# A change to a kernel

A Trainium2 kernel in Tile. Each change is traced through the code before it is run; then its result is given, and at the end why.

## The inputs

From the reference program:

~~~python
D_MODEL = 1024
BATCH = 1
SEQ = 2048
DEPTH = 1
GRID_W = 64
CTX_LEN = 256
D_MIX = D_MODEL
F_WIDTH = D_MIX // 4
N_FGROUPS = 4
FGROUP_DIM = F_WIDTH // N_FGROUPS
SSD_WIDTH = D_MIX - F_WIDTH
SSD_HEAD_DIM = 64
SSD_HEADS = SSD_WIDTH // SSD_HEAD_DIM
SSD_GROUPS = 4
HEADS_PER_GROUP = SSD_HEADS // SSD_GROUPS
D_STATE = 128
BC_WIDTH = SSD_GROUPS * D_STATE
CONV_DIM = SSD_WIDTH + 2 * BC_WIDTH
D_CONV = 7
CHUNK = 128
XBC_OFF = F_WIDTH + SSD_WIDTH
IN_WIDTH = XBC_OFF + CONV_DIM + 2 * SSD_HEADS
D_FF = -(-8 * D_MODEL // (3 * 256)) * 256
N_MOD = 6
EPS = 1e-6
kernel_name = 'fourier_ssd_hybrid_prefix_block'
_drawn_inputs = setup_inputs
def setup_inputs(seed: int = 0) -> dict:
    key = jax.random.key(seed)
    ks = jax.random.split(key, 24)
    nrm = lambda k, shape, fan_in: jax.random.normal(k, shape, jnp.float32) * fan_in ** -0.5
    gain = lambda k, n: 1.0 + 0.05 * jax.random.normal(k, (DEPTH, n), jnp.float32)
    dt0 = jnp.exp(jax.random.uniform(ks[10], (DEPTH, 2, SSD_HEADS), jnp.float32)
                  * (math.log(0.1) - math.log(0.001)) + math.log(0.001))
    return {
        'x': jax.random.normal(ks[0], (BATCH, SEQ, D_MODEL), jnp.float32),
        'c': jax.random.normal(ks[1], (BATCH, D_MODEL), jnp.float32),
        'ctx': jax.random.normal(ks[2], (BATCH, CTX_LEN, D_MODEL), jnp.float32),
        'c_ctx': jax.random.normal(ks[3], (D_MODEL,), jnp.float32),
        'w_ada': nrm(ks[4], (DEPTH, D_MODEL, N_MOD * D_MODEL), D_MODEL),
        'b_ada': 0.01 * jax.random.normal(ks[5], (DEPTH, N_MOD * D_MODEL), jnp.float32),
        'g_pre_mix': gain(ks[6], D_MODEL),
        'g_post_mix': gain(ks[7], D_MODEL),
        'g_pre_ffn': gain(ks[8], D_MODEL),
        'g_post_ffn': gain(ks[9], D_MODEL),
        'w_in': nrm(ks[11], (DEPTH, D_MODEL, IN_WIDTH), D_MODEL),
        'conv_w': nrm(ks[12], (DEPTH, CONV_DIM, D_CONV), D_CONV),
        'conv_b': 0.01 * jax.random.normal(ks[13], (DEPTH, CONV_DIM), jnp.float32),
        'dt_bias': dt0 + jnp.log(-jnp.expm1(-dt0)),
        'a_log': jnp.log(jax.random.uniform(ks[14], (DEPTH, 2, SSD_HEADS), jnp.float32, 1.0, 16.0)),
        'd_skip': 1.0 + 0.1 * jax.random.normal(ks[15], (DEPTH, SSD_HEADS), jnp.float32),
        'g_ssd': gain(ks[16], SSD_WIDTH),
        'w_out': nrm(ks[17], (DEPTH, D_MIX, D_MODEL), D_MIX),
        'w_gate': nrm(ks[18], (DEPTH, D_MODEL, D_FF), D_MODEL),
        'w_up': nrm(ks[19], (DEPTH, D_MODEL, D_FF), D_MODEL),
        'w_down': nrm(ks[20], (DEPTH, D_FF, D_MODEL), D_FF),
    }
def setup_inputs(seed=0):
    import zlib
    import numpy as np
    out = dict(_drawn_inputs(seed))
    spreads = {}
    factors = {'ctx': 5.439, 'c_ctx': 3.494, 'b_ada': 3.351, 'conv_b': 8.0, 'd_skip': 27.769}
    for name, (base, spread) in spreads.items():
        noise = np.random.default_rng([zlib.crc32(name.encode()), seed]).standard_normal(out[name].shape)
        drawn = base * np.exp(spread * noise) if base else spread * noise
        out[name] = __import__('jax').numpy.asarray(drawn.astype(out[name].dtype))
    for name, factor in factors.items():
        out[name] = (out[name] * factor).astype(out[name].dtype)
    return out
~~~

## The kernel

This version passes the check below. Parts that the changes do not touch are left out, as marked.

~~~python
import heapq
import math
from contextlib import ExitStack
from types import SimpleNamespace
import numpy as np
import concourse.bass as bass
import concourse.tile as tile
from concourse import mybir
from concourse._compat import with_exitstack
F32 = mybir.dt.float32
F32R = mybir.dt.float32r
BF16 = mybir.dt.bfloat16
# ... lines 13 to 17 left out
P = 128
D = 1024
KD = D // P
SEQ = 2048
CTX = 256
NCH = SEQ // P
# ... lines 24 to 27 left out
NH = 12
HD = 64
# ... lines 30 to 59 left out
class Pace:
# ... lines 61 to 79 left out
    def step(self, chain):
        self.t = chain.t
        wait = next(chain.gen, self)
        chain.done = wait is self
# ... lines 84 to 92 left out
    def drain(self, *chains):
        self.forced += 1
        for chain in chains:
            while not chain.done:
                issued = self.issued
                self.step(chain)
                if self.issued == issued and not chain.done and self.heap:
                    other = heapq.heappop(self.heap)[2]
                    if not other.done:
                        if other is not chain:
# ... lines 103 to 131 left out
def fourier_ssd_block(ctx, tc, a):
    nc = tc.nc
    pace = Pace()
    V, S, G, T = (Paced(e, n, pace) for e, n in
# ... lines 136 to 153 left out
    wp = ctx.enter_context(tc.tile_pool(name="wp", bufs=2))
    gs = ExitStack()
    cq = gs.enter_context(tc.tile_pool(name="cq", bufs=1))
    g_ = gs.enter_context(tc.tile_pool(name="g", bufs=2))
# ... lines 158 to 165 left out
    def act(slot, dt=F32R, shape=(P, KD, 512)):
# ... lines 167 to 170 left out
        raw = wp.tile(shape, F32, tag="raw", name="raw", bufs=4)
        dma(raw, src)
        return raw
    def wparts(raw, shape, engine=V, first=None, pool=wp, tags=("hi", "lo")):
# ... lines 175 to 177 left out
        engine.tensor_tensor(lo, raw, hi.bitcast(F32), op=ALU.subtract)
# ... lines 179 to 181 left out
    def rsqrt_steps(ssq, n, scale, out):
# ... lines 183 to 186 left out
        G.tensor_tensor(y, ms, mhalf[:, 0:n], op=ALU.pow)
# ... lines 188 to 194 left out
    def steps(gen, n=99):
        for _ in range(n):
            if next(gen, 0) == 0:
                return
# ... lines 199 to 209 left out
    def load_rows(pool, src, tags=("xt",) * 4):
        xt = []
        for t, rows in enumerate(src):
            xx = pool.tile([P, D], F32, tag=tags[t], name="xt", bufs=4 if tags[t] == "xt" else 2)
            dma(xx, rows)
            xt.append(xx)
        return xt
    def norm_steps(pool, xt, junk="v"):
        n = len(xt)
        ssq = pool.tile([P, 4], F32, tag="ssq", name="ssq")
        for t in range(n):
            jk = pool.tile([P, D], BF16, tag=junk, name="junk")
            S.activation(jk, xt[t], AF.Square, accum_out=ssq[:, t : t + 1])
            yield
        rs = []
        for _ in rsqrt_steps(ssq[:, 0:n], n, 1.0 / D, rs):
            yield
        for t in range(n):
            V.tensor_scalar(xt[t], xt[t], rs[0][:, t : t + 1], None, ALU.mult)
            yield
    def modulate_steps(pool, xt, hi, lo, scol, shcol, psum, tags=("v",), share=False, ks=range(KD)):
        n = len(xt)
        w = n * P
        for k in ks:
            ps = psum()
            for t in range(n):
                T.transpose(ps[:, t * P : (t + 1) * P], xt[t][:, k * P : (k + 1) * P], ident)
# ... lines 237 to 239 left out
            (G if share and k % 4 in (1, 2) else V).tensor_tensor(lo[:, k, 0:w], v[:, 0:w], hi[:, k, 0:w].bitcast(F32),
                                                        op=ALU.subtract)
# ... lines 242 to 270 left out
    def ada_load(half, kb):
        src = w_ada[kb * P : (kb + 1) * P, 0 : 2 * D].rearrange("p (q h c) -> h p q c", q=2, h=2)
# ... lines 273 to 295 left out
    mods_d = [scratch(f"mod{i}", [1, D]) for i in range(4)]
    def ada_steps():
        for i in range(4):
            acc = g_.tile([P, D], F32, tag="adacc", name="adacc", bufs=1)
            for kb in range(KD):
                wa = wp.tile([P, D], F32, tag="raw", name="adaw", bufs=4)
                dma(wa, w_ada[kb * P : (kb + 1) * P, (2 + i) * D : (3 + i) * D])
                yield 4.0
                while pace.window is False:
# ... lines 305 to 308 left out
                else:
                    S.activation(wa, wa, AF.Copy, scale=ccol[:, kb : kb + 1])
                    G.tensor_tensor(acc, acc, wa, op=ALU.add)
                yield 2.0
            br = wp.tile([1, D], F32, tag="raw", name="br", bufs=4)
            yield 2.0
            dma(br, a["b_ada"][:, (2 + i) * D : (3 + i) * D])
# ... lines 316 to 320 left out
            if i != 1:
                gr = wp.tile([1, D], F32, tag="raw", name="gr", bufs=4)
# ... lines 323 to 347 left out
    def project(w, acts, half=None, beside=None):
        ps = mm()
        for i, act_i in enumerate(acts):
            for k in range(KD):
# ... lines 352 to 354 left out
                if k == 5 and act_i[2] == 512:
                    pace.window = pace.window is not None
# ... lines 357 to 361 left out
    def dt_section(acts, sec):
# ... lines 363 to 396 left out
        V.tensor_tensor(z, u, z, op=ALU.mult)
        yield
        V.tensor_tensor(u, z, z, op=ALU.mult)
# ... lines 400 to 411 left out
        V.tensor_tensor(v3(da), v3(dt), b24(aneg), op=ALU.mult)
# ... lines 413 to 420 left out
        V.tensor_tensor(z, ps[:, n24 : 2 * n24], ac, op=ALU.subtract)
# ... lines 422 to 427 left out
        if sec < 2:
# ... lines 429 to 433 left out
            V.tensor_tensor(lda[:, c0 : c0 + nch, :].rearrange("p c h -> p (c h)"), u, ac, op=ALU.subtract)
# ... lines 435 to 441 left out
    def conv(ps, n, row, j, res):
# ... lines 443 to 451 left out
        for k in (2, 4, 1, 5, 0, 6):
# ... lines 453 to 455 left out
            while convs[0] is not u:
# ... lines 457 to 504 left out
    def weighted(ci, d, xt):
        xd = g_.tile([P, NH * HD], F32, tag="xd", name="xd", bufs=1)
        G.tensor_tensor(heads(xd), heads(xt), hb(scs[:, ci, d * NH : (d + 1) * NH]), op=ALU.mult)
        return xd
    def chunk_state(ci, d, xd, bt, h_prev, h, ahead=None):
        es = slice(d * NH, (d + 1) * NH)
        if h_prev is not None:
            G.tensor_tensor(heads(h), heads(h_prev), hb(hdec[:, ci, es]), op=ALU.mult)
        yield
        for hh in range(2):
# ... lines 515 to 520 left out
            if h_prev is None:
# ... lines 522 to 532 left out
    def load_tok(c):
        sec, i = (2, c - NCH) if c >= NCH else divmod(c, 8)
        xt = g_.tile([P, NH * HD], F32, tag="l_x", name="l_x")
        dma(xt, xtok_d[sec][i])
        bt = g_.tile([P, BB * P], F32, tag="l_b", name="l_b")
        dma(bt, btok_d[sec][i])
        return xt, bt
    def scan_steps(sec):
        if sec == 2:
            x0, b0 = load_tok(NCH)
            x1, b1 = load_tok(NCH + 1)
# ... lines 544 to 546 left out
            xd = yield from chunk_state(NCH, 0, xd, b0, None, hf, (NCH + 1, 0, x1))
            xd = yield from chunk_state(NCH + 1, 0, xd, b1, hf, hstate["f"], (NCH + 1, 1, x1))
# ... lines 549 to 572 left out
    def butterfly(dst, src, pool):
        s = pool[:, 0:2, :]
        d = pool[:, 2:4, :]
        G.tensor_tensor(d, src[:, 0:2, :], src[:, 2:4, :], op=ALU.subtract)
# ... lines 577 to 579 left out
        V.tensor_tensor(dst(2), s[:, 0, :], s[:, 1, :], op=ALU.subtract)
        re, im = slice(0, P), slice(P, 2 * P)
        V.tensor_tensor(dst(1)[:, re], d[:, 0, re], d[:, 1, im], op=ALU.add)
        V.tensor_tensor(dst(1)[:, im], d[:, 0, im], d[:, 1, re], op=ALU.subtract)
        V.tensor_tensor(dst(3)[:, re], d[:, 0, re], d[:, 1, im], op=ALU.subtract)
        V.tensor_tensor(dst(3)[:, im], d[:, 0, im], d[:, 1, re], op=ALU.add)
        yield
    def fourier_steps():
        tt = act("B", F32, (P, 4, 4, 256))
        wk = act("B", F32, (P, 4, 4, 256))
        for fb in range(2):
# ... lines 591 to 611 left out
                        turned.append((xx, tm, tn, math.sin(th)))
                    yield from spare()
                    for xx, tm, tn, ci in turned:
                        V.scalar_tensor_tensor(xx[:, 0:P], tn[:, P : 2 * P], -ci, tm[:, 0:P], ALU.mult, ALU.add)
                        V.scalar_tensor_tensor(xx[:, P : 2 * P], tn[:, 0:P], ci, tm[:, P : 2 * P], ALU.mult, ALU.add)
                    yield
            fo = wk[:, 0:2].rearrange("p a b c -> p (a b c)")
            fov = fo.rearrange("p (l q r) -> p r q l", q=4, r=4)
            for p in range(4):
                kf = g_.tile([P, 4, 2, P], F32, tag="xt", name="kf", bufs=4)
                dma(kf, a["k_f"][:, p])
                gg = g_.tile([P, 4, 256], F32, tag="xt", name="gg", bufs=4)
                yield from butterfly(lambda q: gg[:, q, :], tt[:, p], wk[:, 3])
                yield 0.3
                ps = bank()
                for q in range(4):
                    for i in range(2):
                        T.matmul(ps[:, q * P : (q + 1) * P], gg[:, q, i * P : (i + 1) * P], kf[:, q, i, :],
                                 start=i == 0, stop=i == 1)
                S.copy(fov[:, p], ps.rearrange("p (q l) -> p q l", q=4))
                yield
            put(fT_d[fb], fo)
    def group(kind, sec):
        return [(kind, j, sec) for j in range({"z": ZB, "u": 2, "x": XB, "B": BB, "C": CB}[kind])]
    c_, light = group("B", 2) + group("x", 2), group("z", 0)[4:] + group("u", 0)
    blocks = group("z", 0)[:4] + [("dt", 0, 2)]
    for i, blk in enumerate(light + group("B", 0)):
        blocks += c_[i : i + 1] + [blk]
    blocks += c_[8:]
    x_ = group("x", 0)
    blocks += x_[:5] + [("dt", 0, 0)] + x_[5:] + group("C", 0)
    u_, b_, x_, z_ = group("u", 1), group("B", 1), group("x", 1), group("z", 1)
    cl = group("C", 1)
    blocks += u_ + [("dt", 0, 1)] + b_ + x_
    blocks += [cl[0], z_[0], cl[1], z_[1], cl[2], cl[3]] + z_[2:]
    def modulated(sec, xt, slot, *how):
        s = 1 if sec == 2 else 0
        hi, lo = act(slot), act(slot)
        return (hi, lo, len(xt) * P), modulate_steps(g_, xt, hi, lo, scc[:, s, :], shc[:, s, :], *how)
    wraw, wq = {}, {}
    def want(bi):
        if bi < len(blocks) and blocks[bi][0] != "dt":
            kind, j, sec = blocks[bi]
            c0 = off[kind] + j * P
            wraw[bi] = wload(w_in[:, :, c0 : c0 + P], [P, KD, P])
    def split(bi, *engines, **where):
        if bi in wraw:
            wq[bi] = wparts(wraw.pop(bi), [P, KD, P], *engines, **where)
        yield
    PAIRS = ((3, 2), (1, 0))
    NJ = NF // 2
    GATE_UP = (w_gate, w_up)
    TOGETHER = ((0, 0), (0, NJ - 1), (1, 0))
    def sequence(p, j):
        if (p, j) in TOGETHER:
            return [(m, i) for i in (0, 4, 2, 1, 3, 6, 5) for m in range(2)]
        return [(m, i) for m in range(2) for i in range(7)]
    stream = [("a", p, j, m, i) for p in range(2) for j in range(NJ) for m, i in sequence(p, j)]
    stream += [("d", p, i, f, None) for p in range(2) for i in range(7) for f in range(NJ)]
    quads, sums, ready = {}, {}, {}
    pos = [0, 0]
    quarters, last_use = [], {}
    for n, (kind, p, j, m, i) in enumerate(stream):
        if kind == "a":
            for h in {0: (0,), 1: (0, 1), 2: (0,), 3: ()}.get(i, (1,)):
                if (j + NJ * p, m, h) not in last_use:
                    quarters.append((j + NJ * p, m, h))
                last_use[j + NJ * p, m, h] = n
    def quad_load():
        j, m, h = quarters[len(quads)]
        c = 256 * (j % NJ)
        quads[j, m, h] = wload(GATE_UP[m][:, 4 * h : 4 * h + 4, c : c + 256], [P, 4, 256])
    def quad(j, m, r, h):
# ... lines 685 to 707 stand in the diff
        if kind == "d":
            return down_parts(p, j, m)
        j += NJ * p
        src = weight_block(j, m, i)
        w = wp.tile([P, 2, 4, P], F32R, tag=("hi", "lo")[pos[1] % 2], name="wa")
        S.copy(w[:, 0], src)
        V.tensor_tensor(w[:, 1], src, w[:, 0].bitcast(F32), op=ALU.subtract)
        while len(quads) < len(quarters) and last_use[quarters[len(quads) - 4]] <= pos[1]:
            quad_load()
        return w
    ORDER = ((1, 2, 6, 7, 4, 5, 3), (1, 6, 7, 4, 5, 3, 2))
    PIECE = {1: 0, 2: 1, 4: 2, 5: 3, 6: 4, 7: 5, 3: 6}
    SHARE = (("A", (11, 0), (11, 1)), ("A", (21, 0), (21, 1)), ("q", (11, 2), (22, 2)), ("B", (21, 2), (12, 2)),
             ("C", (12, 0), (12, 1)), ("B", (22, 0), (22, 1))), \
            (("C", (11, 0), (11, 1)), ("A", (12, 0), (12, 1)), ("B", (11, 2), (12, 2)), ("A", (22, 0), (22, 1)),
             ("q", (22, 2), (21, 2)), ("B", (21, 0), (21, 1)))
    wblock = {}
    def qslot(shape, dt=F32):
        return ff.p3.tile(list(shape), dt, tag="q", name="slot")
    def down_load(p, blk, g):
        tag, *share = next(e for e in SHARE[p] if (blk, g) in e)
        if (p, share[0]) not in wblock:
            shape = (P, 2, 4, 512)
            place = qslot(shape) if tag == "q" else act(tag, F32, shape)
            for e in range(2):
                wblock[p, share[e]] = place[:, e]
        n = min(4, NJ - 4 * g)
        k, c = blk // 10 - 1, blk % 10 - 1
        dma(wblock[p, (blk, g)][:, 0:n], w_down[:, k, 4 * g : 4 * g + n, c * 512 : (c + 1) * 512])
    hraw, hpos = {}, [0, 0]
    def hidden_loads(ahead):
        while hpos[0] < min(hpos[1] + ahead + 1, 14 * ((NJ + 1) // 2)):
            pi, f2 = divmod(hpos[0], (NJ + 1) // 2)
            p, i = divmod(pi, 7)
            n = min(2, NJ - 2 * f2)
            raw = wp.tile([P, 2, 512], F32, tag="raw", name="hraw", bufs=4)
            dma(raw[:, 0:n], hgate_d[p][f2][:, 0:n, PIECE[ORDER[p][i]]])
            hraw[pi, f2] = raw
            hpos[0] += 1
    def down_parts(p, i, f):
        hpos[1] = (7 * p + i) * ((NJ + 1) // 2) + f // 2
        hidden_loads(3 if f % 2 == 0 else 2)
        def block(b):
            return wblock[p, (b, f // 4)][:, f % 4]
        def temp():
            return ta[0].tile([P, 512], F32, tag="ws", name="wt", bufs=4)
        def sub(engine, out, x, y):
            engine.tensor_tensor(out, x, y, op=ALU.subtract)
            return out
        i_ = ORDER[p][i]
        if i_ in (1, 5):
            src = block(11)
        elif i_ in (2, 3):
            src = block({2: 21, 3: 22}[i_])
        elif i_ == 6:
            sub(G, block(11), block(12), block(11))
            src = sub(V, temp(), block(22), block(11))
        elif i_ == 7:
            src = sub(G, temp(), block(22), block(12))
        else:
            src = sub(G, temp(), block(11), block(22))
            V.tensor_tensor(src, src, block(21), op=ALU.add)
        w = wp.tile([P, 2, 512], F32R, tag=("hi", "lo")[pos[1] % 2], name="wd")
        S.copy(w[:, 0], src)
        sub(V, w[:, 1], src, w[:, 0].bitcast(F32))
        raw = hraw[7 * p + i, f // 2][:, f % 2]
        tag, bufs = (("xt", 2), ("sg", 3))[pos[1] // 2 % 2]
        h = ta[0].tile([P, 2, 512], F32R, tag=tag, name="hd", bufs=bufs)
        S.copy(h[:, 0], raw)
        sub(V, h[:, 1], raw, h[:, 0].bitcast(F32))
        return w, h
    def fetch(n):
        while pos[1] < min(pos[0] + n, len(stream)):
# ... lines 781 to 786 left out
    x2_d = [scratch(f"x2{c}", [P, D]) for c in range(NCH)]
# ... lines 788 to 790 left out
    def chunk_loads(c, fourier=True):
        ch = SimpleNamespace(c=c)
        s, i = divmod(c, 8)
        cs = slice(i * P, (i + 1) * P)
        ch.xt, ch.bt = load_tok(c)
        ch.hf = g_.tile([P, NH * HD], F32, tag="lh", name="l_h", bufs=1)
        dma(ch.hf, hin_d[c])
        ch.bT = g_.tile([P, BB, P], F32, tag="v", name="l_bT")
        dma(ch.bT, bT_d[s].rearrange("g n q -> n g q")[:, :, cs])
        ch.cT = g_.tile([P, CB, P], F32, tag="l_cT", name="l_cT")
        dma(ch.cT, cT_d[s].rearrange("g n q -> n g q")[:, :, cs])
        off = g_.tile([P, D], F32, tag="u", name="off")
        ch.off = off[:, 0 : NH * HD]
        ch.fch = off[:, NH * HD :].rearrange("p (j q) -> p j q", j=2)
# ... lines 805 to 813 left out
        ch.sz = g_.tile([P, ZB, P], F32, tag="tok", name="l_sz")
# ... lines 815 to 819 left out
    def decay_loads(ch):
        s, i = divmod(ch.c, 8)
        av = acs_d[s][i * 24 : (i + 1) * 24].rearrange("(d h) q -> d h q", d=2)
        ch.ab = []
        for g in range(NG):
            ab = g_.tile([P, 2, HPG, P], F32, tag="xt", name="ab", bufs=4)
# ... lines 826 to 828 left out
    def fourier_split(ch):
        ch.yh = wp.tile([P, KD, P], F32R, tag="hi", name="yh")
        ch.yl = wp.tile([P, KD, P], F32R, tag="lo", name="yl")
        S.copy(ch.yh[:, 0:2, :], ch.fch)
        G.tensor_tensor(ch.yl[:, 0:2, :], ch.fch, ch.yh[:, 0:2, :].bitcast(F32), op=ALU.subtract)
    def state_prep(ch):
        ch.h = hs["b"]
        if ch.c > 0:
            ch.xd = weighted(ch.c, 1, ch.xt)
            hs["b"] = new_h()
            G.tensor_tensor(heads(hs["b"]), heads(ch.h), hb(hdec[:, ch.c, NH:]), op=ALU.mult)
# ... lines 840 to 844 left out
        ch.sc = g_.tile([P, NG, P], F32, tag="sc", name="sc")
        S.copy(ch.sc.rearrange("p g q -> p (g q)"), ps)
        dg = g_.tile([P, NG, P], F32, tag="v", name="dg")
        ch.ds = g_.tile([P, NG], F32, tag="ds", name="ds")
# ... lines 849 to 852 left out
        ch.offb = g_.tile([P, NH * HD], F32, tag="adacc", name="offb", bufs=1)
# ... lines 854 to 882 left out
    def skip_terms(ch):
        dq = g_.tile([P, NH], F32, tag="dq", name="dq")
        V.tensor_tensor(dq.rearrange("p (g r) -> p g r", r=HPG), dtb1[:, ch.c, :].rearrange("p (g r) -> p g r", r=HPG),
                        ch.ds.unsqueeze(2).to_broadcast([P, NG, HPG]), op=ALU.mult)
        V.tensor_tensor(dq, dq, dsk, op=ALU.add)
        yield
        xq = g_.tile([P, NH * HD], F32, tag="xd", name="xq", bufs=1)
        G.tensor_tensor(heads(xq), heads(ch.xt), hb(dq), op=ALU.mult)
        yield
        V.tensor_tensor(ch.offb, ch.offb, xq, op=ALU.add)
        yield
    def decay_shift(ch, g):
        for d in range(2):
            for r in range(HPG):
                e = d * NH + g * HPG + r
                S.activation(ch.ab[g][:, d, r, :], ch.ab[g][:, d, r, :], AF.Identity, bias=lda[:, ch.c, e : e + 1])
    def decay_pick(ch, g):
        w = ch.ab[g][:, 1]
        V.copy_predicated(w, tri[0].bitcast(I32).unsqueeze(1).to_broadcast([P, HPG, P]), ch.ab[g][:, 0])
        S.activation(w, w, AF.Exp)
    def decay_scores(ch, g):
        w = ch.ab[g][:, 1]
        V.tensor_tensor(w, w, ch.sc[:, g, :].unsqueeze(1).to_broadcast([P, HPG, P]), op=ALU.mult)
    def weights(ch):
        decay_shift(ch, 0)
        yield
        for g in range(NG):
            if g + 1 < NG:
                decay_shift(ch, g + 1)
            decay_pick(ch, g)
            yield
            if g > 0:
                decay_scores(ch, g - 1)
                yield
        decay_scores(ch, NG - 1)
        yield
    def outputs_mm(ch):
        ch.yT = pair().rearrange("p a b -> p (a b)")
        for o in (ch.off, ch.offb):
            for j in range(XB):
                T.matmul(ch.yT[:, j * P : (j + 1) * P], o[:, j * P : (j + 1) * P], ident,
                         start=o is ch.off and j % 4 == 0, stop=False, is_transpose=True)
        for h in range(NH):
            T.matmul(ch.yT[(h % 2) * HD : (h % 2 + 1) * HD, (h // 2) * P : (h // 2 + 1) * P],
                     ch.xt[:, h * HD : (h + 1) * HD], ch.ab[h // HPG][:, 1, h % HPG, :],
                     start=False, stop=h in (6, 7, NH - 2, NH - 1))
    def gate(ch):
        ch.yg = g_.tile([P, ZB, P], F32, tag="acc", name="yg")
        V.tensor_tensor(ch.yg.rearrange("p j q -> p (j q)"), ch.yT[:, 0 : ZB * P],
                        ch.sz.rearrange("p j q -> p (j q)"), op=ALU.mult)
        S.copy(ch.yh[:, 2:, :], ch.yg)
    def gate_split(ch):
        V.tensor_tensor(ch.yl[:, 2:, :], ch.yg, ch.yh[:, 2:, :].bitcast(F32), op=ALU.subtract)
        ch.sq = ch.off.rearrange("p (j q) -> p j q", j=ZB)
        S.activation(ch.sq, ch.yg, AF.Square)
    def square_sums(ch):
        sq = ch.sq
        V.tensor_tensor(sq[:, 0:3], sq[:, 0:3], sq[:, 3:6], op=ALU.add)
        V.tensor_tensor(sq[:, 0], sq[:, 0], sq[:, 1], op=ALU.add)
        V.tensor_tensor(sq[:, 0], sq[:, 0], sq[:, 2], op=ALU.add)
    def out_mm(ps, ch, ks, n, of=None):
        of = of or ks
        for k in ks:
            for j, (a_, w_) in enumerate(((ch.yh, wo_hi[n]), (ch.yl, wo_hi[n]), (ch.yh, wo_lo[n]))):
                T.matmul(ps[:, n, :], a_[:, k, :], w_[:, k, :], start=k == of[0] and j == 0,
                         stop=k == of[-1] and j == 2)
    def fourier_mm(ch):
        ch.pf = mm()
        for n in range(2):
            out_mm(ch.pf, ch, (0, 1), n)
    def fourier_out(ch):
        if ch.c > 0:
            ch.o = wp.tile([P, D], F32, tag="raw", name="o", bufs=4)
        S.copy(ch.o, ch.pf.rearrange("p a b -> p (a b)"))
    def group_norm(ch):
        ps = bank()
# ... lines 959 to 967 stand in the diff
        return rsqrt_steps(sq, 1, 1.0 / D, ch.r2)
    def mix_scale(ch):
        V.scalar_tensor_tensor(ch.o, ch.o, ch.r2[0], hs["gmix"], ALU.mult, ALU.mult)
    def residual_load(ch):
        if ch.c > 0:
            ch.xr = wp.tile([P, D], F32, tag="raw", name="xr", bufs=4) if ch.c > 2 else g_.tile([P, D], F32, tag="acc", name="xr")
        dma(ch.xr, x_d[ch.c * P : (ch.c + 1) * P, :])
    def residual(ch, engine):
        engine.tensor_tensor(ch.xr, ch.xr, ch.o, op=ALU.add)
        dma(x2_d[ch.c], ch.xr)
    def tile_norm(t, pair, xf, pool, tag, bufs):
        r, q = divmod(t, 4)
        xn = pool.tile([P, D], F32, tag=tag, name="xn", bufs=bufs)
        dma(xn, x2_d[4 * pair[r] + 3 - q])
        sq = sm.tile([P, 1], F32, tag="sq2", name="sq2", bufs=2)
        jk = xf[r][:, :, (3 - q) * P : (4 - q) * P]
        yield
        S.activation(jk, xn.rearrange("p (k q) -> p k q", k=KD), AF.Square, accum_out=sq)
        yield
        rs = rsqrt_cols(sq, 1, 1.0 / D)
        yield
        V.tensor_scalar(xn, xn, rs, None, ALU.mult)
        normed[t] = xn
    def tile_modulate(t, xn, xf, psum, n):
        r, q = divmod(t, 4)
        out = xf[r][:, :, (3 - q) * P : (4 - q) * P]
        for kk in range(0, KD, n):
            ps = psum()
            for k in range(n):
                T.transpose(ps[:, k * P : (k + 1) * P], xn[:, (kk + k) * P : (kk + k + 1) * P], ident)
            yield
            for k in range(n):
                S.activation(out[:, kk + k, :], ps[:, k * P : (k + 1) * P], AF.Identity,
                             bias=mcol[:, kk + k : kk + k + 1], scale=mcol[:, 8 + kk + k : 9 + kk + k])
    normed, third = {}, []
    def third_sum(xf, t):
        if t > 3:
            x = xf[1][:, :, (7 - t) * P : (8 - t) * P]
            V.tensor_tensor(x[:, 0:4], x[:, 4:8], x[:, 0:4], op=ALU.subtract)
    def norms():
        for t in sorted(prep):
            steps(prep[t], 1)
    EARLY = 4
    TILE_AT = (13, 12, 10, 9, 7, 6, 4, 3)
    prep = {}
    last_sz = []
    def chunk_front(ch):
        state_prep(ch)
        yield 2.0
        steps(scores(ch))
        yield
        yield from state_terms(ch)
        yield
        yield from skip_terms(ch)
    def chunk_step(c, ch, nx, pv):
        if nx:
            state_prep(nx)
        outputs_mm(ch)
        if nx:
            decay_loads(nx)
            gate_load(nx)
        r2 = mix_out(pv) if pv else idle
        w = st = sk = score = idle
        if nx:
            score = scores(nx)
            next(score)
            w, st, sk = weights(nx), state_terms(nx), skip_terms(nx)
        gate(ch)
        steps(score)
        gate_split(ch)
        steps(r2)
        if third:
            third_sum(xf, third.pop())
# ... lines 1041 to 1049 left out
        if pv:
            mix_scale(pv)
            residual(pv, G)
# ... lines 1053 to 1058 left out
        ch.py = mm()
# ... lines 1060 to 1081 left out
            prep[t] = tile_norm(t, PAIRS[0], xf, *((wp, "raw", 4) if t % 2 else (g_, "acc", 2)))
            next(prep[t])
        out_mm(ch.py, ch, range(2 + EARLY, KD), 1, range(2, KD))
    def last_step(ch, pv):
# ... lines 1086 to 1088 left out
        r2 = mix_out(pv)
        square_sums(ch)
        steps(r2)
        mix_scale(pv)
        residual(pv, V)
# ... lines 1094 to 1097 left out
        ch.py = mm()
# ... lines 1099 to 1102 left out
        raw = wp.tile([P, 2, 512], F32, tag="raw", name="wo", bufs=4)
        dma(raw, w_out[2 * kp * P : 2 * (kp + 1) * P, n * 512 : (n + 1) * 512].rearrange("(k p) c -> p k c", p=P))
        return raw
    def load_wo(n, slot):
        wo_hi.append(act(slot))
        wo_lo.append(act(slot))
        for kp in range(KD // 2):
            raw = wo_raw.pop(0) if n else wo_load(n, kp)
            for kk in range(2):
# ... lines 1112 to 1114 left out
                V.scalar_tensor_tensor(wo_lo[n][:, k, :], raw[:, kk, :], g, wo_hi[n][:, k, :].bitcast(F32),
                                       ALU.mult, ALU.subtract)
# ... lines 1117 to 1123 left out
    def post_mix_rows():
        hs["gmix"] = g_.tile([P, D], F32, tag="dtp", name="gmix", bufs=1)
# ... lines 1126 to 1144 left out
    with tc.manual_schedule(engines=ordered):
# ... lines 1146 to 1158 left out
        for k in range(KD):
# ... lines 1160 to 1167 left out
            if k in (1, 5):
                steps(split(k // 5, G))
# ... lines 1170 to 1184 left out
        def modulate0(k):
# ... lines 1186 to 1188 left out
            (G if k % 2 else V).tensor_tensor(lo0[:, k], v, hi0[:, k].bitcast(F32), op=ALU.subtract)
        pz = [mm(), mm()]
        nm1, nm2 = norm_steps(g_, xt1, "sc"), norm_steps(g_, xt2, "sc")
        for bi in first:
            for k in range(4):
# ... lines 1194 to 1196 left out
                if q in (3, 5):
                    steps(split(q // 2 + 1, (V, G)[q // 4], pool=g_, tags=("u", "acc")))
# ... lines 1199 to 1236 left out
        for bi in first:
            for k in range(KD):
                if bi == 0:
                    steps(nm2, 3)
                if bi == 1:
                    steps(m02, 1)
                    if k == 1:
                        S.copy(w48[:, :, 0:24], dtraw)
                        V.tensor_tensor(w48[:, :, 24:48], dtraw, w48[:, :, 0:24].bitcast(F32), op=ALU.subtract)
# ... lines 1246 to 1254 left out
        nblk = len(blocks)
        plain = [bi for bi in range(nblk) if blocks[bi][0] != "dt"]
# ... lines 1257 to 1260 left out
        def section_chain(i, slot_free):
            xt = load_rows(g_, section_rows(1, i))
            yield 7.0
            yield from norm_steps(g_, xt, "sc")
# ... lines 1265 to 1267 left out
            chain = [pace.start(modulate_steps(g_, xt, hi, lo, scc[:, 0, :], shc[:, 0, :], bank, ("v",), True, range(o, KD, 2)))
# ... lines 1269 to 1274 left out
        def settled(kinds, sec):
            return all(b in chains and chains[b].done for b in range(2, nblk) if blocks[b][0] in kinds and blocks[b][2] == sec)
        def finish_block(bi, ps):
            kind, j, sec = blocks[bi]
            live = [chains[b] for b in plain if b in chains and not chains[b].done and (blocks[b][2] == 2) == (sec == 2)]
            pace.drain(*live[:-1])
            two = after(bi, 2)
            brief = two < nblk and any(blocks[b][2] == 2 for b in (after(bi, 1), two))
            splits[two] = pace.start(split(two, *((V, V) if brief and blocks[two][2] != 2 else (V,) if brief else (G,))))
# ... lines 1284 to 1292 left out
        first1 = min(b for b in plain if blocks[b][2] == 1)
        bi = 4
        while bi < nblk:
            kind, j, sec = blocks[bi]
            if kind == "dt":
                pace.drain(*[chains[b] for b in chains if blocks[b][0] == "dt"])
# ... lines 1299 to 1314 left out
                want(after(bi, 3))
                pz = [mm(), mm()]
                pace.drain(splits[b1])
                for i, b in ((0, bi), (0, b1), (1, bi), (1, b1)):
                    if i == 1 and b == bi:
                        pace.drain(prep1[1])
                    for k in range(KD):
                        project_step(pz[b - bi], wq[b], acts[1][i], i, k)
                        pace.due()
                    if i == 1:
                        finish_block(b, pz[b - bi])
                fnet = pace.start(when(lambda: settled("u", 1), fourier_steps()))
                bi += 2
                continue
            if bi == plain[-3]:
                pace.window = None
                pace.drain(ada)
                pace.drain(*[chains[b] for b in chains if blocks[b][0] != "z"], scan[1])
                begin_outputs()
                pend.append(chunk_loads(NCH - 1, False))
                front = pace.start(chunk_front(pend[0]), 5.0)
                wts = pace.start(when(lambda: fnet.done, late_steps()), 1.0)
            if bi == plain[-2]:
                pace.hurry = True
            if bi == plain[-1]:
                pace.due()
                pace.drain(fnet, front, wts)
                pace.drain(*late)
                wo1 = load_wo(1, "C")
            if after(bi, 1) == first1:
                ps = project(wq.pop(bi), acts[sec], lambda: begun.update({1: True}))
            elif bi == plain[-1]:
                ps = project(wq.pop(bi), acts[sec], beside=wo1)
            else:
                ps = project(wq.pop(bi), acts[sec])
            finish_block(bi, ps)
            if kind == "x" and j == XB - 1:
                scan[sec] = pace.start(when(lambda sec=sec: settled("xB", sec), scan_steps(sec)), 8.0)
            bi += 1
        fourier_split(pend[0])
        pace.window = None
        pace.drain(chains[plain[-1]], chains[plain[-2]])
        wo_rest.append(wo1)
        post_mix_rows()
        xf = [act("A", F32) for _ in range(2)]
        ch, pv = pend[0], None
        gate_load(ch)
        nx = chunk_loads(NCH - 2)
        ff = SimpleNamespace()
        def feed_forward(ch, r1):
            gs.close()
            ff.p3 = ctx.enter_context(tc.tile_pool(name="p3", bufs=3, reuse_waits="tile"))
            ta.append(ctx.enter_context(tc.tile_pool(name="ta", bufs=2, reuse_waits="tile")))
            ff.x = xs0 = Blocks(xf)
            xs0.parts(0)
            fetch(1)
            steps(r1)
            xs0.parts(4)
            rows = ff.p3.tile([P, 4, D], F32, tag="q", name="rows")
            hs["gmix"], ch.xr, ch.o = (rows[:, i] for i in range(3))
            dma(hs["gmix"], mods_d[0].rearrange("a d -> (a d)").partition_broadcast(P))
            residual_load(ch)
            fourier_out(ch)
            quad_load()
            fetch(2)
        hgate_d = [[scratch(f"hg{p}{j}", [P, 2, 7, 512]) for j in range((NJ + 1) // 2)] for p in range(2)]
        def slot(i):
            tag = "qBBCqqC"[i]
            if tag == "q":
                return ff.p3.tile([P, 2, 4, 512], F32R, tag="q", name="slot")
            return act(tag, F32R, (P, 2, 4, 512))
        def mbank(tag):
            return ff.pac.tile([P, 512], F32, tag=tag, name="m" + tag, bufs=1)
# ... lines 1388 to 1402 stand in the diff
                V.tensor_tensor(sl[:, 1], src, sl[:, 0].bitcast(F32), op=ALU.subtract)
        def gate_up(p, blocks, step, last):
            late = idle
            for j in range(NJ):
                together = (p, j) in TOGETHER
                if together:
                    step(99)
                bb = mm()
                b1 = [bb[:, m, :] for m in range(2)]
                sg = None
                st = [SimpleNamespace(b={}) for _ in range(2)]
                for m, i in sequence(p, j):
                    s = st[m]
                    if i in (1, 2, 3):
                        s.b[i] = mbank(({1: "m2", 2: "m0", 3: "m2"}, {1: "t", 2: "m1", 3: "t"})[m][i] if together else f"m{i - 1}")
                    ps = b1[m] if i in (0, 4) else s.b[{5: 2, 6: 3}.get(i, i)]
                    w, x = next_w(), blocks.slots[i]
                    for k in range(4):
                        for n, (wi, xi) in enumerate(((0, 0), (0, 1), (1, 0))):
                            T.matmul(ps, w[:, wi, k, :], x[:, xi, k, :], start=i < 4 and k == 0 and n == 0,
                                     stop=k == 3 and n == 2, skip_group_check=i > 3)
                    if i in (3, 4) and m == 0 and sg is None:
                        sg = [ta[0].tile([P, 2, 512], F32, tag="sg", name="sg", bufs=3) for _ in range(2)]
                    if i == 0:
                        s.u2 = ta[0].tile([P, 512], F32, tag="u", name="u2", bufs=4)
                        S.copy(s.u2, ps)
                    elif i in (1, 2):
                        if i == 1:
                            V.tensor_tensor(s.u2, s.u2, ps, op=ALU.add)
                        if 1 in s.b and 2 in s.b:
                            s.u3 = ta[0].tile([P, 512], F32, tag="u", name="u3", bufs=4)
                            V.tensor_tensor(s.u3, s.u2, s.b[2], op=ALU.add)
                    else:
                        part = {4: (0, 0), 6: (0, 1), 5: (1, 0), 3: (1, 1)}[i]
                        out = sg[part[0]][:, part[1]] if sg else None
                        if i == 4:
                            if m == 0:
                                S.activation(out, ps, AF.Silu)
                            else:
                                V.tensor_tensor(out, out, ps, op=ALU.mult)
                        else:
                            u = s.u3 if i == 3 else s.u2
                            if m == 0:
                                V.tensor_tensor(out, u, ps, op=ALU.add)
                                S.activation(out, out, AF.Silu)
                            else:
                                if together:
                                    c = s.u3 if i == 6 else u
                                else:
                                    c = u if i != 5 else ta[0].tile([P, 512], F32, tag="u", name="c", bufs=4)
                                V.tensor_tensor(c, u, ps, op=ALU.add)
                                (V if together or i == 6 else G).tensor_tensor(out, out, c, op=ALU.mult)
                    if j == NJ - 1 and m == 1:
                        last(i)
                    if (m, i) == (0, 2):
                        steps(late)
                    step()
                    yield
                late = hidden(p, j, sg, j == NJ - 1)
                next(late)
            steps(late)
        def hidden(p, j, sg, last):
            (a11, a21), (a12, a22) = ((sg[r][:, 0], sg[r][:, 1]) for r in range(2))
            s = ta[0].tile([P, 4, 512], F32, tag="hs", name="hs", bufs=1)
            e = V if last else G
            e.tensor_tensor(s[:, 0], a21, a22, op=ALU.add)
            e.tensor_tensor(s[:, 1], s[:, 0], a11, op=ALU.subtract)
            G.tensor_tensor(s[:, 2], a11, a21, op=ALU.subtract)
            G.tensor_tensor(s[:, 3], a12, s[:, 1], op=ALU.subtract)
            yield 1
            out = hgate_d[p][j // 2][:, j % 2]
            dma(out[:, 1:3], sg[1])
            dma(out[:, 0], a11)
            dma(out[:, 3:7], s)
        for c in range(NCH - 1, 0, -1):
            chunk_step(c, ch, nx, pv)
            if c == 1:
                quad_load()
                quad_load()
            pv, ch, nx = ch, nx, chunk_loads(c - 2) if c > 1 else None
        last_step(ch, pv)
        pv = ch
        pxs.close()
        pas = ExitStack()
        ff.pac = pas.enter_context(tc.tile_pool(name="pac", bufs=1, space=PSUM, reuse_waits="tile"))
        xs0 = ff.x
        def prepare():
            for t in range(8):
                for _ in tile_norm(t, PAIRS[1], xf1, ta[0], "xt", 2):
                    yield
                yield
                for _ in tile_modulate(t, normed.pop(t), xf1, lambda: mbank("t"), 4):
                    pass
                yield
                third_sum(xf1, t)
        pre = [idle]
# ... lines 1499 to 1504 stand in the diff
                hidden_loads(1)
            if i in (2, 4):
                down_load(0, (11, 21)[i // 4], 2)
        run = gate_up(0, xs0, beside, last0)
# ... lines 1509 to 1526 stand in the diff
    pre[0] = prepare()
    steps(run, 999)
    xs_step = [0]
    def early(n=2):
        xs_step[0] += n == 2
        if xs_step[0] in (85, 95, 105, 115):
            down_load(0, *((11, 0), (11, 1), (21, 0), (21, 1))[(xs_step[0] - 85) // 10])
    steps(gate_up(1, xs1, early, last1), 999)
    pas.close()
    pms.close()
    pb = ctx.enter_context(tc.tile_pool(name="pb", bufs=8, space=PSUM, reuse_waits="tile"))
    gffn = [ta[0].tile([P, 512], F32, tag="u", name="gffn", bufs=4) for _ in range(2)]
    for n in range(2):
        dma(gffn[n], mods_d[3][:, n * 512 : (n + 1) * 512].rearrange("a d -> (a d)").partition_broadcast(P))
    half = [slice(0, 512), slice(512, D)]
    def squares(src, sq, t, n):
        jk = ta[0].tile([P, 512], BF16, tag="u", name="jk", bufs=4)
        S.activation(jk, src, AF.Square, accum_out=sq[:, t, n : n + 1])
    def rows_load(p, r):
        ff.x2 = act("C", F32, (P, 4, D))
        b = PAIRS[p][r]
        for t in range(4):
            dma(ff.x2[:, t], x2_d[4 * b + t])
    def finish(p, r, o, sq):
        ss = ta[0].tile([P, 4], F32, tag="fss", name="fss", bufs=2)
        V.tensor_tensor(ss, sq[:, :, 0], sq[:, :, 1], op=ALU.add)
        rs = []
        for _ in rsqrt_steps(ss, 4, 1.0 / D, rs):
            yield
        for t in range(4):
            for n in range(2):
                oh = o[:, t, half[n]]
                V.scalar_tensor_tensor(oh, oh, rs[0][:, t : t + 1], gffn[n], ALU.mult, ALU.mult)
                G.tensor_tensor(oh, oh, ff.x2[:, t, half[n]], op=ALU.add)
                yield
        b = PAIRS[p][r]
        dma(out_d[4 * b * P : 4 * (b + 1) * P, :].rearrange("(t p) d -> p t d", p=P), o)
    def finish_last(p, o, sq, acc):
        b = PAIRS[p][0]
        for t in range(4):
            sq1 = ta[0].tile([P, 1], F32, tag="fsq1", name="fsq1", bufs=4)
            jk = ta[0].tile([P, 512], BF16, tag="u", name="jk", bufs=4)
            S.activation(jk, acc[t], AF.Square, accum_out=sq1)
            ss = ta[0].tile([P, 1], F32, tag="fss1", name="fss1", bufs=4)
            V.tensor_tensor(ss, sq[:, t, 1:2], sq1, op=ALU.add)
            rq = []
            run = rsqrt_steps(ss, 1, 1.0 / D, rq)
            steps(run, 1)
            y = wp.tile([P, D], F32, tag="raw", name="y", bufs=4)
            V.tensor_tensor(y[:, half[0]], acc[t], gffn[0], op=ALU.mult)
            steps(run)
            rows = out_d[(4 * b + t) * P : (4 * b + t + 1) * P, :]
            for n in (1, 0):
                yh, oh, x2 = y[:, half[n]], (o[:, t, half[1]] if n else y[:, half[0]]), ff.x2[:, t, half[n]]
                if t < 2 or (t == 2 and n):
                    S.activation(yh, oh, AF.Copy, scale=rq[0])
                    G.tensor_tensor(yh, yh, x2, op=ALU.add)
                else:
                    V.scalar_tensor_tensor(yh, oh, rq[0], x2, ALU.mult, ALU.add)
                if t > 1:
                    dma(rows[:, half[n]], yh)
            if t < 2:
                dma(rows, y)
    def schedule(p):
        at = {}
        if p == 0:
            at = {(0, 2): (0, 12, 0), (0, 5): (0, 12, 1), (0, 8): (0, 22, 0), (1, 1): (0, 22, 1), (1, 4): (0, 12, 2), (1, 7): (0, 22, 2),
                  (4, 2): (1, 11, 0), (4, 6): (1, 11, 1), (5, 2): (1, 12, 0), (5, 6): (1, 12, 1), (5, 9): (1, 11, 2),
                  (6, 0): (1, 12, 2), (6, 3): (1, 22, 0), (6, 7): (1, 22, 1)}
            rows = {(5, 4): 1, (6, 10): 0}
        else:
            at = {(0, 3): (1, 22, 2), (1, 0): (1, 21, 2), (1, 3): (1, 21, 0), (1, 6): (1, 21, 1)}
            rows = {(4, 4): 1, (6, 2): 0}
        return at, rows
    def down(p, prev):
        at, rows = schedule(p)
        order = ORDER[p]
        run = prev
        for pos_, i in enumerate(order):
# ... lines 1606 to 1614 left out
            while f < NJ:
# ... lines 1616 to 1622 left out
                for ff_ in range(f, f + m):
                    if (pos_, ff_) in at:
                        down_load(*at[pos_, ff_])
                    steps(run, 2)
# ... lines 1627 to 1629 left out
            steps(run)
            run = idle
            if i == 1:
                ff.o1 = qslot((P, 4, D))
                sq1, sq2 = (ta[0].tile([P, 4, 2], F32, tag="fsq", name="fsq", bufs=3) for _ in range(2))
            if i == 7:
                ff.o2 = qslot((P, 4, D))
# ... lines 1637 to 1663 left out
            if i == 5:
                run = finish(p, 1, ff.o2, sq2)
# ... lines 1666 to 1671 left out
def kernel(**inputs):
# ... lines 1673 to 1681 left out
    args["out"] = nc.dram_tensor("out_0_dram", (1, SEQ, D), F32, kind="ExternalOutput").ap()
# ... lines 1683 to 1686 left out
~~~

## The check

Each version is built for the chip and then run in the instruction-level simulator with its race detector on. The run must end, and the outputs must be finite and agree with the reference within bounds. A version can fail by a data race, a semaphore race, a deadlock, NaN or inf, wrong values, a read of memory that it has not written, or a refusal by the build. The simulator fills memory that was never written with NaN and refuses most reads of bytes that still belong to an earlier tile. Tile gives a tile its slot at its first write; tiles of one tag take their slots in the order in which the code first writes them, while other ready work may be reordered; a deadlock over slots is found when the kernel is built.

## Change 1, to the kernel above

~~~diff
--- before.py
+++ after.py
@@ -685,23 +685,24 @@
         return quads[j, m, h][:, :, r * P : (r + 1) * P]
     def weight_block(j, m, i):
         key = j, m
+        e = V if j == 0 else G
         if i == 0:
             return quad(j, m, 0, 0)
         if i in (4, 5):
             return quad(j, m, i - 4, 1)
         if i == 1:
             s1, s2 = (ta[0].tile([P, 4, P], F32, tag="ws", name="ws", bufs=4) for _ in range(2))
-            G.tensor_tensor(s1, quad(j, m, 1, 0), quad(j, m, 1, 1), op=ALU.add)
-            G.tensor_tensor(s2, s1, quad(j, m, 0, 0), op=ALU.subtract)
+            e.tensor_tensor(s1, quad(j, m, 1, 0), quad(j, m, 1, 1), op=ALU.add)
+            e.tensor_tensor(s2, s1, quad(j, m, 0, 0), op=ALU.subtract)
             sums[key] = s1, s2
         if i in (1, 3):
             return sums[key][i == 1]
         if i == 2:
             s = ta[0].tile([P, 4, P], F32, tag="ws", name="ws", bufs=4)
-            G.tensor_tensor(s, quad(j, m, 0, 0), quad(j, m, 1, 0), op=ALU.subtract)
+            e.tensor_tensor(s, quad(j, m, 0, 0), quad(j, m, 1, 0), op=ALU.subtract)
         else:
             s = sums.pop(key)[1]
-            G.tensor_tensor(s, quad(j, m, 0, 1), s, op=ALU.subtract)
+            e.tensor_tensor(s, quad(j, m, 0, 1), s, op=ALU.subtract)
         return s
     ta = []
     def make(kind, p, j, m, i):
@@ -959,9 +960,9 @@
         T.matmul(ps[:, 0:1], ch.sq[:, 0], ones[:, 0:1], start=True, stop=True)
         ch.r1 = []
         return rsqrt_steps(ps[:, 0:1], 1, 1.0 / (NH * HD), ch.r1)
-    def mix_out(ch, pool=g_, tag="v"):
+    def mix_out(ch, pool=g_, tag="v", bufs=2):
         V.scalar_tensor_tensor(ch.o, ch.py.rearrange("p a b -> p (a b)"), ch.r1[0], ch.o, ALU.mult, ALU.add)
-        jk = pool.tile([P, D], BF16, tag=tag, name="jk", bufs=2 if pool is g_ else 4)
+        jk = pool.tile([P, D], BF16, tag=tag, name="jk", bufs=bufs)
         sq = sm.tile([P, 1], F32, tag="sq1", name="sq1", bufs=2)
         S.activation(jk, ch.o, AF.Square, accum_out=sq)
         ch.r2 = []
@@ -1388,15 +1389,19 @@
         class Blocks:
             def __init__(self, xf):
                 self.xf, self.slots = xf, {}
-            def parts(self, i):
+            def blocks(self):
                 x1, x2 = self.xf
-                b11, b21, b12, b22 = x1[:, 0:4], x1[:, 4:8], x2[:, 0:4], x2[:, 4:8]
+                return x1[:, 0:4], x1[:, 4:8], x2[:, 0:4], x2[:, 4:8]
+            def sum(self, i):
+                b11, b21, b12, b22 = self.blocks()
                 if i == 1:
                     V.tensor_tensor(b11, b11, b12, op=ALU.add)
                 elif i == 3:
                     V.tensor_tensor(b12, b22, b11, op=ALU.subtract)
                 elif i == 5:
                     V.tensor_tensor(b21, b21, b11, op=ALU.subtract)
+            def parts(self, i):
+                b11, b21, b12, b22 = self.blocks()
                 src = {0: b11, 1: b11, 2: b12, 3: b12, 4: b21, 5: b21, 6: b22}[i]
                 sl = self.slots[i] = slot(i)
                 S.copy(sl[:, 0], src)
@@ -1499,6 +1504,7 @@
         def beside(n=2):
             steps(pre[0], n)
         def last0(i):
+            xs1.sum(i)
             xs1.parts(i)
         def last1(i):
             if i == 0:
@@ -1509,18 +1515,21 @@
         steps(run, 1)
         xs0.parts(2)
         steps(run, 1)
+        xs0.sum(1)
+        steps(run, 2)
         xs0.parts(1)
-        steps(run, 3)
+        xs0.sum(3)
+        steps(run, 1)
         xs0.parts(3)
+        steps(run, 2)
+        xs0.parts(6)
         steps(run, 1)
-        r2 = mix_out(pv, ta[0], "u")
+        xs0.sum(5)
+        r2 = mix_out(pv, ta[0], "xt", 2)
         steps(run, 1)
-        xs0.parts(6)
         steps(r2)
-        steps(run, 1)
         mix_scale(pv)
         residual(pv, V)
-        steps(run, 1)
         xs0.parts(5)
     xf1 = [act("A", F32) for _ in range(2)]
     xs1 = Blocks(xf1)
~~~

### Trace

1. The diff, hunk by hunk.
   - `weight_block`: four `G.tensor_tensor` calls become `e`, which is V for `j == 0` and otherwise G. It touches `ws` tiles (ta, bufs 4) and the `raw` quads.
   - `mix_out`: the junk tile's `bufs` becomes a parameter with default 2.
   - `Blocks`: the in-place sums for i = 1, 3, 5 move from `parts` into `sum`; `blocks()` gives the four views of `xf`.
   - `last0`: `xs1.sum(i)` is called before `xs1.parts(i)`.
   - The opening of the first gate/up run: sums, parts, steps and `mix_out` are regrouped, and the junk moves from tag "u" to tag "xt", bufs 2.

2. Which `j` selects V? `make` runs `j += NJ * p` before `weight_block(j, m, i)`, so only pass 0, block 0 does. Operands are [P, 4, P] F32 slices of SBUF tiles, both starting at partition 0. VectorE accepts two SBUF inputs, and no different start quadrants arise. `sums[key]` is written at i = 1 and read at i = 3 and 6; the sequence for (0,0) is 0,4,2,1,3,6,5, so the write comes first. Legal, with the same fp32 arithmetic.

3. Can V now block on a `ws` slot that only later work frees? For j = 0 the `ws` tiles are: stream 4 `s`, stream 5 `s`, stream 6 `s1,s2`, stream 7 `s1,s2`. The four slots are full after stream 6. Stream 7 takes the slots of streams 4 and 5, whose only readers are `S.copy(w[:, 0], src)` and the V subtract in `make`, both issued earlier. The copy of stream 4 can wait for the `hi`/`lo` slot of stream 0, freed by the matmuls of item 0, which do not depend on stream 7. Streams 8 and 9 read each `s1`; streams 10 and 11 then take those slots and read `s2`. Every release precedes its need.

4. Does V wait for a new DMA? The four quarters of j = 0 are (0,0,0), (0,1,0), (0,0,1), (0,1,1). Streams 0 to 3 use them directly as `src`, and V already runs `V.tensor_tensor(w[:, 1], src, ...)` on them. By stream 4 V has passed all four loads, so no added wait on a `raw` slot appears. One of the four `quad_load` calls is in left-out lines, but this change does not alter it. V and G results meet consumers on S and V through tiles, where Tile places the semaphores; the Trainium skill's Vector page warns that same-engine read-after-write needs one, and no manual synchronization is written here.

5. Are matmul operands ready at every step? Items run in pairs m = 0, 1.
   - `steps(run,1)`: item 0 (i=0), slot 0 made in `feed_forward`.
   - `parts(2)`, item 1, `sum(1)`, then two steps: items 2 and 3 (i=4), slot 4 from `feed_forward`.
   - `parts(1)`, `sum(3)`, one step: item 4 (i=2), slot 2 exists.
   - `parts(3)`, two steps: item 5 (i=2) and item 6 (i=1), slot 1 exists.
   - `parts(6)`, one step: item 7 (i=1).
   - `sum(5)`, `mix_out`, one step: item 8 (i=3), slot 3 exists.
   - `steps(r2)`, scale, residual, `parts(5)`; the remaining items 9 to 13 use slots 3, 6, 5.
   The total is 1+1+2+1+2+1+1 = 9; the old total 1+1+3+1+1+1+1 is also 9. No slot is missing.

6. Do early sums destroy bytes still wanted? `sum(1)` adds b12 into b11 after `parts(0)` copied the old b11. `sum(3)` sets b12 = b22 - b11 after `parts(2)` took b12 and after `sum(1)` read it; `parts(1)` reads only b11. `sum(5)` sets b21 = b21 - b11 after `parts(4)` copied b21. `parts(6)` reads b22, which no sum writes. Values equal the former ones. The reads by S and V before each overwrite are on tracked tiles.

7. Is any sum missed or doubled? For xs0, `sum` is called once each for 1, 3, 5. For xs1, `last0(i)` runs at `j == NJ - 1 and m == 1`, and (0, NJ-1) is in `TOGETHER`, so i comes as 0,4,2,1,3,6,5, with `sum(i)` just before `parts(i)`. Calls with 0, 4, 2, 6 match no branch. `parts(0)` and `parts(4)` in `feed_forward` need no sum. The method name `sum` lives only on the class. All covered.

8. Do slot orders change? `slot` tags are "qBBCqqC": B is 2 then 1, C is 3 then 6, and q is 0, 4, `rows`, 5, as before. Slot 5 needs the place of `rows`, which is released after `residual(pv, V)` and its DMA; `parts(5)` still follows those. The two C places hold earlier weights whose matmuls belong to `last_step`, earlier on TensorE. `xf1` takes the "A" places after the last read by `parts(5)`. No cycle.

9. Does `mix_out` one item later hold PSUM too long? `ch.py` is read by its first V instruction, still within block 0; the next `mm()` in `gate_up` comes at j = 1, after item 13. `ch.r1` was filled by `steps(r1)` in `feed_forward`. The returned `r2` generator is run by `steps(r2)` before `mix_scale` reads `ch.r2[0]`. Single-buffered bank "m2" goes from (0,1) to (0,3); its reader `V.tensor_tensor(s.u2, s.u2, ps)` is issued at item 6, before item 8.

10. Is tag "xt" in ta fit for the junk? Its other users are `xn` [P, 1024] F32 and `hd` [P, 2, 512], each 4096 bytes with bufs 2. The junk is 2048 bytes with bufs 2, so the tag does not grow. It is written by one activation and never read; later `xn` tiles wait for its release. It lies over memory of the closed `g_` pool, and the pool's slots carry waits on the earlier tiles. "u" loses one of its tiles, leaving u2, u2, u3, u3 for four places. The printed other calls, `mix_out(pv)` with `g_` and "v", get 2, the same number as before.

11. Does DRAM order hold? `residual(pv, V)` still writes `x2_d[0]` before `pre[0] = prepare()` starts reading those rows.

12. Weighing: steps 2 to 11 found no fault. The riskiest access is `sum(3)` overwriting b12 ahead of its split; the earlier `xs0.parts(2)` line closes it, since b12 is copied there and `sum(1)` has already read it. Next is V taking the `ws` work, closed by step 3. The forecast is that the version passes.

Verdict before the run: it passes the check (chance of passing: 90 in 100).

### Result

The version passed the check. It also gave the right result on a Trainium2 chip.

## Why change 1 passed

A near version deadlocked:

~~~text
DeadlockException: Deadlock detected!
Tile xn_9617 (needed by I-9618, InstDMACopy from kernel.py::982) is waiting for a slot of tag 'xt' of pool 'ta' (bufs=2); all of that tag's slots are held by xn_9458, xn_9529.
Tile raw_9371 (needed by I-9372, InstDMACopy from kernel.py::172) is waiting for a slot of tag 'raw' (without tag= or offset=, a tile's tag is its name) of pool 'wp' (bufs=4); all of that tag's slots are held by raw_9083, raw_9144, raw_9242, raw_9269.
Tile slot_9364 (needed by I-9365, InstTensorCopy from kernel.py::113) is waiting for a slot of tag 'q' of pool 'p3' (bufs=3); all of that tag's slots are held by rows_9140, slot_9127, slot_9137.
[cut]
~~~

From that version to this one:

~~~diff
--- before.py
+++ after.py
@@ -961,7 +961,7 @@
         ch.r1 = []
         return rsqrt_steps(ps[:, 0:1], 1, 1.0 / (NH * HD), ch.r1)
-    def mix_out(ch, pool=g_, tag="v"):
+    def mix_out(ch, pool=g_, tag="v", bufs=2):
         V.scalar_tensor_tensor(ch.o, ch.py.rearrange("p a b -> p (a b)"), ch.r1[0], ch.o, ALU.mult, ALU.add)
-        jk = pool.tile([P, D], BF16, tag=tag, name="jk", bufs=2 if pool is g_ else 4)
+        jk = pool.tile([P, D], BF16, tag=tag, name="jk", bufs=bufs)
         sq = sm.tile([P, 1], F32, tag="sq1", name="sq1", bufs=2)
         S.activation(jk, ch.o, AF.Square, accum_out=sq)
@@ -1526,13 +1526,10 @@
         steps(run, 1)
         xs0.sum(5)
-        steps(run, 1)
-        xs0.parts(5)
-        steps(run, 1)
-        r2 = mix_out(pv, ta[0], "u")
+        r2 = mix_out(pv, ta[0], "xt", 2)
         steps(run, 1)
         steps(r2)
-        steps(run, 1)
         mix_scale(pv)
         residual(pv, V)
+        xs0.parts(5)
     xf1 = [act("A", F32) for _ in range(2)]
     xs1 = Blocks(xf1)
~~~

The place most easily broken is the third place of `p3` tag "q" (`bufs=3`). Slots 0 and 4 hold two places for all of pass 0, because `gate_up` reads `blocks.slots[i]` for every `j`. The third is `rows`, which carries `hs["gmix"]`, `ch.xr` and `ch.o`; it is free only after `residual(pv, V)` and its DMA. Here `xs0.parts(5)` is written after that call, so its `S.copy(sl[:, 0], src)` waits only for earlier work.

The near version wrote `xs0.parts(5)` before `mix_out`. Its message shows this: slot_9364, needed by I-9365 (likely that copy), waits for "q", held by rows_9140, slot_9127 and slot_9137. The operations that free `rows` stand behind the copy on the Scalar queue and behind the split's subtract on the Vector queue, so neither moves. The waits on 'xt' and 'raw' are likely the backlog.

The rule, from the code and the message: under `tc.manual_schedule(engines=ordered)` (the list itself is in left-out lines) an engine issues its work in written order, and a tile's first write into a full tag waits for a release.

The junk's move to "xt" may matter too: after eight items two `u2` and two `u3` fill "u". What "u" would have done there was not run.

The trace in hindsight. Step 8 decided it: `rows` is released by `residual`, and `parts(5)` follows.

Step 3 is false in "streams 10 and 11 then take those slots": `s = sums.pop(key)[1]` is overwritten in place, so they take no new `ws` slot. Its conclusion stands.

Step 9 is false in "`mix_out` one item later": formerly 1+1+3+1 = 6 items preceded it, now 1+1+2+1+2+1 = 8, so it is two later.

The result settles the doubts over the junk in "xt" and over Vector taking the `ws` work. Step 4 set aside a `quad_load` in left-out lines; step 8's account of the "A" and "C" places rests on the left-out body of `act`.

To carry over. When in-order work is regrouped around a tile that needs a full tag's slot, list that tag's holders and check that, for at least one of them, every operation releasing it is written before the new tile's first write.
